# A change to a kernel

A Trainium2 kernel in Tile. Each change is traced through the code before it is run; then its result is given, and at the end why.

## The inputs

From the reference program:

~~~python
D_MODEL = 1024
BATCH = 1
SEQ = 2048
DEPTH = 1
HEAD_DIM = 64
A_Q_HEADS = 8
A_KV_HEADS = 2
A_WINDOW = 128
B_GROUPS = ((128, 1), (512, 4), (2048, 16))
B_HEADS_PER_GROUP = 8
A_WIDTH = A_Q_HEADS * HEAD_DIM
B_WIDTH = B_HEADS_PER_GROUP * HEAD_DIM
N_BRANCHES = 2
N_BUCKETS = 32
MAX_DISTANCE = 1024
REL_HEADS = A_Q_HEADS + len(B_GROUPS) * B_HEADS_PER_GROUP
PROJ_SIZES = (A_WIDTH, A_KV_HEADS * HEAD_DIM, A_KV_HEADS * HEAD_DIM,
              len(B_GROUPS) * B_WIDTH, len(B_GROUPS) * B_WIDTH, len(B_GROUPS) * B_WIDTH,
              A_WIDTH, B_WIDTH, N_BRANCHES * D_MODEL)
IN_WIDTH = sum(PROJ_SIZES)
EPS = 1e-6
NEG_INF = -1e30
kernel_name = "hybrid_gated_window_dilated_attention_block"
_drawn_inputs = setup_inputs
def setup_inputs(seed: int = 0) -> dict:
    key = jax.random.key(seed)
    ks = jax.random.split(key, 16)
    f32 = jnp.float32
    x = jax.random.normal(ks[0], (BATCH, SEQ, D_MODEL), f32)
    norm_gain = 1.0 + 0.02 * jax.random.normal(ks[1], (DEPTH, D_MODEL), f32)
    w_in = jax.random.normal(ks[2], (DEPTH, D_MODEL, IN_WIDTH), f32) * D_MODEL ** -0.5
    q_norm_a = 1.0 + 0.02 * jax.random.normal(ks[3], (DEPTH, HEAD_DIM), f32)
    k_norm_a = 1.0 + 0.02 * jax.random.normal(ks[4], (DEPTH, HEAD_DIM), f32)
    q_norm_b = 1.0 + 0.02 * jax.random.normal(ks[5], (DEPTH, HEAD_DIM), f32)
    k_norm_b = 1.0 + 0.02 * jax.random.normal(ks[6], (DEPTH, HEAD_DIM), f32)
    sink_a = 0.5 * jax.random.normal(ks[7], (DEPTH, A_Q_HEADS), f32)
    rel_bias = 0.5 * jax.random.normal(ks[8], (N_BUCKETS, REL_HEADS), f32)
    w_branch_a = jax.random.normal(ks[9], (DEPTH, A_WIDTH, D_MODEL), f32) * A_WIDTH ** -0.5
    w_branch_b = jax.random.normal(ks[10], (DEPTH, B_WIDTH, D_MODEL), f32) * B_WIDTH ** -0.5
    b_merge = 0.1 * jax.random.normal(ks[11], (DEPTH, N_BRANCHES, D_MODEL), f32)
    w_out = jax.random.normal(ks[12], (DEPTH, D_MODEL, D_MODEL), f32) * D_MODEL ** -0.5
    return {"x": x, "norm_gain": norm_gain, "w_in": w_in, "q_norm_a": q_norm_a,
            "k_norm_a": k_norm_a, "q_norm_b": q_norm_b, "k_norm_b": k_norm_b,
            "sink_a": sink_a, "rel_bias": rel_bias, "w_branch_a": w_branch_a,
            "w_branch_b": w_branch_b, "b_merge": b_merge, "w_out": w_out}
def setup_inputs(seed=0):
    import zlib
    import numpy as np
    out = dict(_drawn_inputs(seed))
    spreads = {}
    factors = {'norm_gain': 8.0,
     'q_norm_a': 8.0,
     'k_norm_a': 8.0,
     'q_norm_b': 8.0,
     'k_norm_b': 8.0,
     'sink_a': 8.0,
     'rel_bias': 3.027,
     'b_merge': 8.0}
    for name, (base, spread) in spreads.items():
        noise = np.random.default_rng([zlib.crc32(name.encode()), seed]).standard_normal(out[name].shape)
        drawn = base * np.exp(spread * noise) if base else spread * noise
        out[name] = jnp.asarray(drawn.astype(out[name].dtype))
    for name, factor in factors.items():
        out[name] = (out[name] * factor).astype(out[name].dtype)
    return out
~~~

## The kernel

This version passes the check below. Parts that the changes do not touch are left out, as marked.

~~~python
from contextlib import ExitStack
import heapq
import numpy as np
import concourse.bass as bass
import concourse.tile as tile
from concourse import mybir
from concourse.masks import make_identity
F32 = mybir.dt.float32
F16 = mybir.dt.float16
I32 = mybir.dt.int32
U16 = mybir.dt.uint16
BF16 = mybir.dt.bfloat16
AF = mybir.ActivationFunctionType
OP = mybir.AluOpType
AX = mybir.AxisListType
PSUM = bass.MemoryType.PSUM
DRAM = bass.MemoryType.DRAM
S = 2048
D = 1024
NT = S // 128
NCH = D // 128
HD = 64
EPS = 1e-6
DIL = (1, 4, 16)
QKE = 2.0 ** -22
PSC = 2.0 ** 14
VSC = 2.0 ** -20
SX = 2.0 ** 10
SE = S + 256
DCS = (3, 1, 5, 0, 4, 2, 7)
NG = 6
KP = 13
def unit_order():
    us = [("A", 0, 0)]
    for p in range(4):
        us.append(("B", p, 1))
        if p == 0:
            us.append(("A", 1, 0))
        us.append(("B", p, 2))
        us.append(("B", p, 0))
    return us
UNITS = unit_order()
# ... lines 43 to 48 stand in the diff
LV = {'A': 1.111, 'B': 1.829}
OUT = 0.007
B_LAST = 0.763
DRAIN = 0.8
A_MERGE = (0.085, 0.258, 0.51, 0.671, 1.503, 0.761)
B_MERGE = (-0.037, 0.133, 0.333, 0.507, 0.665, 1.053)
Y_PART = (-0.097, 0.483, 0.709, 0.893, 0.943)
Y_DMA = (-0.097, 0.45, 0.55, 1.05, 1.13, 1.2, 1.25)
Y_MAX_DMA = (0.026, 1.4, 1.45)
GATE = (-0.123, -0.064, 0.329)
W_STEP = (0.4, 0.465, 1.9, 0.445, 4.197, 0.146, 0.342)
# ... lines 60 to 65 stand in the diff
Y_MAX = (0.026, 0.815, 0.839)
Y_MAX_A = (0.026, 1.9, 1.95)
X_LOAD = (15.23, 15.24, 18.98, 18.99, 23.61, 30.1, 23.62, 30.09, 30.58, 30.56, 30.55, 30.57, 33.96, 32.57, 32.55, 34.01)
X_SQ = (18.89, 18.9, 18.99, 19, 24.3, 30.11, 24.51, 30.24, 30.89, 30.62, 30.62, 30.62, 37.13, 44.55, 39.37, 40.39)
X_GROUPS = {(0,): (19.24, 19.72, False), (1,): (19.75, 19.76, False), (2, 3): (19.9, 20.54, False), (4, 5, 6, 7): (30.37, 30.48, False), (8, 9, 10, 11): (30.9, 33.71, False), (12, 13, 14, 15): (44.56, 44.57, False)}
X_PE = {0: (19.73, 'DVE', 19.74, 21.64, 21.65, 19.74, 19.88, 23.62), 1: (19.86, 'DVE', 19.87, 19.88, 21.57, 19.87, 20.18, 23.03), 2: (22.35, 'POOL', 24.76, 25.84, 26.01, 23.48, 25.57, 26.5), 3: (22.91, 'DVE', 23.58, 26.05, 27.83, 24.49, 26.48, 26.92), 4: (30.49, 'DVE', 32.46, 34.41, 34.42, 30.51, 31.01, 32.55), 5: (30.61, 'DVE', 33.39, 33.47, 38.01, 32.03, 32.32, 34.66), 6: (30.49, 'DVE', 34.23, 35.31, 36.43, 37.5, 37.74, 39.35), 7: (30.49, 'DVE', 30.88, 30.89, 31.06, 31.89, 32.12, 35.04), 10: (36.95, 'POOL', 41.96, 45.01, 49.86, 38.74, 45.56, 45.57), 13: (44.58, 'POOL', 50.78, 53.44, 61.29, 48.12, 64.82, 66.98)}
# ... lines 72 to 84 stand in the diff
T_P = ((0, 0.0, 0.268), (1, 8.01, 28.65), (2, 35.855, 62.348), (3, 68.255, 93.4), (4, 105.8, 128.184), (5, 139.531, 166.2))
T_U = (('o', 2, 13.983, 26.516), ('b', 0, 41.0, 46.833), ('o', 3, 55.0, 61.183), ('b', 1, 75.5, 81.0), ('o', 0, 89.5, 95.0), ('a', 0, 110.0, 115.5), ('a', 1, 130.3, 135.5), ('o', 1, 151.4, 158.0))
T_YA = ((152.197, 167.837), (172.5, 182.0), (182.5, 194.0), (2.614, 12.084))
T_YB = {0: (195.0, 206.0), 2: (211.0, 216.5), 1: (0.5, 14.266), 3: (0.2, 4.1)}
T_SET = (187.4, 176.0, 14.0, 7.878)
T_OB = (2.4, 0.1)
T_R = (20.0, 1.2)
T_X = ((1, 1, 0.0), (2, 0, 0.02), (2, 1, 0.04), (0, 0, 0.06), (0, 1, 4.0), (3, 0, 14.0), (3, 1, 15.818))
T_S = (2.0, 11.0, 0.819, 2.184, 0.855, 1.611, 0.716, 1.3, 0.8, 0.842)
T_H = (11.881, 8.209)
T_GATE = (0.1, 0.008, 0.513, 0.944, 0.964)
T_W = (0.319, 5.5, 1.1, 7.875, 1.443, 16.788, 17.5, 17.998, 0.415, 1.228)
T_WS = (-0.239, 4.6, 0.0, -0.532, 1.582)
T_B = (20.026, 6.501, 2.11, 1.274)
T_C = (0.178, 0.1, 0.75, 1.065, 1.077, 0.1, 0.156, 1.398)
T_A = (7.888, 0.23, 2.0, 1.777, 2.465)
T_M = (42.0, 12.0, 2.0, 2.0, 1.0, 1.0)
T_OUT = (0.1, 0.1, 1.431, 2.0)
FILLS = ((2, None, (2, 2, 4, 5)), (3, 0, (8, 9, 10, 12)), (4, 1, (17, 18, 20, 21)), (5, 2, (24, 25, 26, 28)), (6, 4, (40, 41, 42, 44)), (9, 7, (64, 65, 66, 68)), (7, 10, (88, 89, 90, 92)), (8, 13, (116, 116, 118, 118)))
XT_BUFS = 14
RING = 576
KQ_COPY = 0.45
V_SLOTS = 12
PT_BUFS = 4
N_BIAS_A = 384
N_BIAS_B = 256
def block_kernel(tc, x, w_units, w_gate, w_mrg, w_brn, w_out, w_bra, gain, qkg, sink, bias_a, bias_b, b_merge, out):
    nc = tc.nc
    V = nc.vector
    A = nc.scalar
    G = nc.gpsimd
# ... lines 116 to 120 left out
    wp = es.enter_context(tc.tile_pool(name="wp", bufs=2))
# ... lines 122 to 152 left out
    def raw_tile():
        return wp.tile([128, NCH, 384], F32, name="wraw", bufs=1)
# ... lines 155 to 164 left out
    def w_gain(u, i):
# ... lines 166 to 168 left out
        done.add(("wg", u, i))
# ... lines 170 to 192 left out
    def w_square(u, i):
        raw = wtiles[u][0]
        done.add(("wq", u, i))
        if len(wtiles[u]) == 1:
            wtiles[u] += [wp.tile([128, NCH, 384], F16, name="wh"), wp.tile([128, NCH, 384], F16, name="wl"),
# ... lines 198 to 202 left out
        assert ("wg", u, i) in done
        c = slice(2 * i, 2 * i + 2)
        A.activation(wtiles[u][2][:, c, :256], raw[:, c, :256], AF.Square, accum_out=wtiles[u][3][:, i:i + 1])
    def w_sum(u):
        assert all(("wq", u, i) in done for i in range(4))
# ... lines 208 to 212 left out
    def w_pow(u):
        raw, wh, wl, ps = wtiles[u]
        s, inv = norm_pow(ps)
        wtiles[u] = [raw, s, inv, wh, wl]
# ... lines 217 to 222 left out
    def w_hi(u, i):
        n = 384 if u < NU else 256
        raw, s, inv, wh, wl = wtiles[u]
        if u < NU:
            for c in (2 * i, 2 * i + 1):
                A.activation(wh[:, c, :], raw[:, c, :], AF.Copy, scale=wgs[u][:, c:c + 1])
# ... lines 229 to 232 left out
        A.activation(wh[:, c, :n], raw[:, c, :n], AF.Copy, scale=s[:])
    def w_lo(u, i):
        n = 384 if u < NU else 256
        raw, s, inv, wh, wl = wtiles[u]
        if u < NU:
            for c in (2 * i, 2 * i + 1):
                V.scalar_tensor_tensor(wl[:, c, :], raw[:, c, :], wgs[u][:, c:c + 1], wh[:, c, :], OP.mult, OP.subtract)
        else:
# ... lines 241 to 243 left out
            V.scalar_tensor_tensor(wl[:, c, :n], raw[:, c, :n], s[:], wh[:, c, :n], OP.mult, OP.subtract)
        done.add(("w", u, i))
        if all(("w", u, k) in done for k in range(4)):
# ... lines 247 to 298 left out
    def tproj(ps, wh, wl, c0, q, nch=NCH, XHt=XH, XLt=XL, ch0=0):
        for f in tproj_list(ps, wh, wl, c0, q, nch, XHt, XLt, ch0):
            f()
    def tproj_list(ps, wh, wl, c0, q, nch=NCH, XHt=XH, XLt=XL, ch0=0):
# ... lines 303 to 305 left out
        for ch in range(ch0, ch0 + nch):
            for w, xx in ((wh, XHt), (wh, XLt), (wl, XHt)):
# ... lines 308 to 324 left out
    def g_square(c, i=None):
# ... lines 326 to 332 left out
        assert all(("gn", c, k) in done for k in ((0, 1) if i is None else (i,)))
# ... lines 334 to 337 left out
    def g_sum(c):
        assert ("gq", c, None) in done or all(("gq", c, k) in done for k in range(2))
# ... lines 340 to 353 left out
    def g_lo(c, i=None):
# ... lines 355 to 358 left out
        if i is None or all(("g", c, k) in done for k in range(2)):
            done.add(("g", c))
    def g_step(c, q):
        assert ("g", c) in done
# ... lines 363 to 366 left out
    def gate_steps(ps, c, q, ih, m):
# ... lines 368 to 378 left out
        def store():
# ... lines 380 to 382 left out
        return tanh, gate, store
    heap, seq = [], [0]
    def at(t, f, *args):
        seq[0] += 1
        heapq.heappush(heap, (t, seq[0], f, args))
    now = [0.0]
    def until(t):
        while heap and heap[0][0] <= t:
            now[0], _, f, args = heapq.heappop(heap)
            f(*args)
    def chain(steps):
        steps = sorted(steps, key=lambda e: e[0])
        done = [0]
        def go(k):
            if done[0] < k or steps[k][1](*steps[k][2:]) is False:
                at(now[0] + .04, go, k)
# ... lines 399 to 484 left out
        ps = pj_p.tile([128, 512], F32, name="pj")
        v = ones[:].bitcast(F16)
        for _ in range(n):
            T.matmul(ps[:, 0:256], lhsT=v[:, 0:128], rhs=v, start=True, stop=True)
    for t in range(NT):
        at(X_LOAD[t], x_load, t)
        at(X_SQ[t], x_square, t)
    at(X_GN, lambda: nc.sync.dma_start(out=gn[:], in_=gain))
    at(X_END[0], small_loads)
    for g, (b, d, pool) in X_GROUPS.items():
        at(b, x_stats, g)
        at(d, x_newton, g, pool)
    for t, (b, engine, *steps) in X_PE.items():
        at(b, x_scale, t, engine)
        for k, d in enumerate(steps):
            at(d, (x_turn, x_hi, x_lo)[k % 3], t, k // 3)
    for t, (b, bt, d, dt) in X_DMA.items():
        at(b, x_hi_rows, t)
        at(bt, x_turn_rows, t, 0)
        at(d, x_lo_rows, t)
        at(dt, x_turn_rows, t, 1)
    for t in range(2):
        for k in range(2):
            at(X_END[0] + 1.2 * (2 * t + k), x_again, t, (XH, XL)[k])
    for b, n in X_WARM:
        at(b, warm, n)
    for c, (ld, gg, gs, gsum, gp_, gh_, gl_) in X_G.items():
        for i in range(2):
            at(ld[i], g_load, c, None, (i,))
        chain([(gg[i], g_gain, c, i) for i in range(2)] + [(gs[i], g_square, c, i) for i in range(2)]
              + [(gsum, g_sum, c), (gp_, g_pow, c)]
              + [(gh_[i], g_hi, c, i) for i in range(2)] + [(gl_[i], g_lo, c, i) for i in range(2)])
    for i in range(4):
        at(X_W["ld"][i], w_load, 0, (i,))
    chain([(X_W["wg"][i], w_gain, 0, i) for i in range(4)] + [(X_W["ws"][i], w_square, 0, i) for i in range(4)]
          + [(X_W["wsum"], w_sum, 0), (X_W["wp"], w_pow, 0)]
          + [(X_W["wh"][i], w_hi, 0, i) for i in range(4)] + [(X_W["wl"][i], w_lo, 0, i) for i in range(4)])
    at(X_END[1], head_gain, 0)
    at(X_END[1] + 1.5, head_gain, 1)
    at(X_END[1] + 3, small_scales)
    banks = {}
    for pos, c, q, halves in X_MM:
        until(pos)
        if (c, q) not in banks:
            banks[c, q] = pj_p.tile([128, 512], F32, name="pj")
        ps = banks[c, q]
        assert ("g", c) in done and all(("x", t, h) in done for i in halves for t in (4 * q + 2 * i, 4 * q + 2 * i + 1) for h in range(2))
        n = 256 * len(halves)
        o = 256 * halves[0]
        mm = [(ch, w, X) for ch in range(NCH) for w, X in ((0, XH), (0, XL), (1, XH))]
        for k, (ch, w, X) in enumerate(mm):
            until(pos + n / 512 * 5.24 * k / 24)
            T.matmul(ps[:, o:o + n], lhsT=gw[c][w][:, ch, :], rhs=X[:, ch, 512 * q + o:512 * q + o + n], start=(k == 0), stop=(k == 23))
        if halves[-1] == 1:
            tanh, gate, store = gate_steps(ps, c, q, gw[c][2], None)
            at(X_EV[q, c][0], tanh)
            at(X_EV[q, c][1], gate)
            at(X_EV[q, c][1] + X_TH, store)
    until(1e9)
    st.close()
    wk = main.enter_context(tc.tile_pool(name="wk", bufs=2, reuse_waits="tile"))
    bp = main.enter_context(tc.tile_pool(name="bp", bufs=1, reuse_waits="tile"))
    def xclass(X, g, r):
        return X[:].rearrange("p c (j d) -> p c d j", d=DIL[g])[:, :, r, :]
    class Unit:
        def __init__(self, u):
            self.kind, self.idx, self.g = UNITS[u]
            self.u = u
            assert ("w", u) in done
            self.wh, self.wl = wtiles[u][3:5]
# ... lines 555 to 589 left out
                self.bias = b
                nc.sync.dma_start(out=b[:], in_=bias_a[self.idx])
            else:
                self.bias = b[:].rearrange("p a b -> p (a b)")[:, :2 * N_BIAS_B].rearrange("p (a b) -> p a b", a=2)
                nc.sync.dma_start(out=self.bias[:], in_=bias_b[self.idx, self.g])
        def bias_scale(self):
            V.tensor_scalar(self.bias[:], self.bias[:], NSIG[self.br][:], None, OP.mult)
    def drain(t):
        return min(t, NPAIR + 1 + DRAIN * (t - NPAIR - 1))
    def subset(X, un, r, c):
        o = (128 * c or S // un.d) - 64 if un.shift else 128 * c
        return xclass((XH, XL)[X], un.g, r)[:, :, o:o + 128]
    ring = wk.tile([128, 6, 2 * RING], F16, name="kq", bufs=1)
    blocks = [0]
    vring = wk.tile([128, V_SLOTS, 2, 130], F16, name="vt", bufs=1)
    vfree = list(range(V_SLOTS))
    G.memset(vring[:, :, :, HD:HD + 1], 2.0 ** -14)
    class Pair:
        def __init__(self, un, subsets):
            self.un, self.subsets = un, subsets
            self.nh = un.nq + un.nk
            self.ps, self.vt = {}, {}
        def matmuls(self, i):
            un, (r, c) = self.un, self.subsets[i]
            self.ps[i] = ps = pj_p.tile([128, 512], F32, name="pj")
            out = []
            h, lo = subset(0, un, r, c), subset(1, un, r, c)
            for ch in range(NCH):
                for lhs, rhs in ((h, un.wh), (h, un.wl), (lo, un.wh)):
                    k = len(out)
# ... lines 620 to 632 stand in the diff
            n = self.nh * HD
            A.activation(self.rw[:, n * i:n * i + n], self.ps[i][:, :n], AF.Copy)
        def v_hi(self, i):
            w = self.nh * HD
            nv = self.un.nv
            k = vfree.pop(0)
            vt = vring[:, k]
            self.un.slot[self.subsets[i]] = k
            psv = self.ps[i][:, w:w + nv * HD].rearrange("p (h e) -> p h e", e=HD)
            A.activation(vt[:, :nv, 0:HD], psv, AF.Copy, scale=VSC)
            self.vt[i] = vt, psv
        def v_lo(self, i):
            vt, psv = self.vt[i]
            nv = self.un.nv
            V.scalar_tensor_tensor(vt[:, :nv, 66:130], psv, VSC, vt[:, :nv, 0:HD], OP.mult, OP.subtract)
            self.un.v[self.subsets[i]] = vt
        def square(self):
            n = 2 * self.nh * HD
            self.sp = wk.tile([128, 2, 6, 2, HD], F16, name="spl")
            self.sq = self.sp[:].rearrange("p a b c d -> p (a b c d)").bitcast(F32)
            A.activation(self.sq[:, :n], self.rw[:, :n], AF.Square)
        def stats(self):
            n = 2 * self.nh
            ss = sm.tile([128, 10], F32, name="qss", bufs=4)
            V.tensor_reduce(ss[:, :n], self.sq[:, :n * HD].rearrange("p (h e) -> p h e", e=HD), AX.X, OP.add)
            V.tensor_scalar(ss[:, :n], ss[:, :n], QKE / HD, self.un.eps[:], OP.mult, OP.add)
            self.ss = ss[:, :n], rs_guess(ss[:, :n], n)
        def newton(self):
            n = 2 * self.nh
            self.rr = sm.tile([128, 10], F32, name="qr", bufs=4)
# ... lines 663 to 676 left out
        def lo(self):
# ... lines 678 to 683 left out
        def turn(self):
            un = self.un
            for i, (r, c) in enumerate(self.subsets):
# ... lines 687 to 691 left out
                if un.shift and c % 4 == 0:
                    at(now[0] + KQ_COPY, self.edge, r, c, o)
# ... lines 694 to 698 left out
            elif un.n == 4:
                A.activation(ring[:, :, o + 512:o + 576], ring[:, :, o:o + 64], AF.Copy)
                un.kq[r, 4] = ring, o + 512
            else:
                first = wk.tile([128, 6, 64], F16, name="kq0", bufs=1)
                A.activation(first[:], ring[:, :, o:o + 64], AF.Copy)
                un.kq[r, un.n] = first, 0
            if c and c + 4 == un.n:
                A.activation(ring[:, :un.nq, o + 512:o + 576], un.kq[r, un.n][0][:, :un.nq, :], AF.Copy)
    class Item:
        def __init__(self, un, r, i, h0):
            self.un, self.r, self.i, self.h0 = un, r, i, h0
            n = un.n
            self.p0 = 0
            if un.kind == "A":
                cs = [c for c in (i - 1, i, i + 1) if 0 <= c < n]
                self.keys = [((0, c), 0, 128) for c in cs]
                self.b0 = 128 * (cs[0] - i + 1)
            elif n == 1:
                cs = [0]
                self.keys = [((r, 0), 0, 128)]
                self.b0 = 64
            else:
                cs = [i, (i + 1) % n]
                self.keys = [((r, i), 0 if i else 64, 128), ((r, i + 1), 0, 128 if i + 1 < n else 64)]
                self.b0 = self.p0 = 0 if i else 64
            self.segs = [(r, c) for c in cs]
            self.W = sum(b - a for _, a, b in self.keys)
            self.width = 128 * len(cs)
        def plan(self, s):
# ... lines 729 to 735 stand in the diff
            at(v, self.values)
            at(v + OUT, self.out, v + OUT)
        def room(self):
            un, W, w = self.un, self.W, self.width
            pr = wk.tile([128, 768], F32, name="pr")
            self.pr = pr[:, :2 * w]
            self.pv = self.pr.rearrange("p (h w) -> p h w", h=2)
            if W < w:
                z0 = 0 if self.p0 else W
                G.memset(self.pv[:, :, z0:z0 + w - W], 0.0)
        def logits(self):
            un = self.un
            q, qo = un.kq[self.r, self.i]
            qo += 64 if un.shift else 0
            runs = []
            for s, k0, k1 in self.keys:
                kt, o = un.kq[s]
                if runs and runs[-1][0] is kt and runs[-1][2] == o + k0:
                    runs[-1][2] = o + k1
                else:
                    runs.append([kt, o + k0, o + k1])
            if un.kind == "A":
                self.sv = [s_p.tile([128, 512], F32, name="s")[:, :self.W] for _ in range(2)]
            else:
                t = s_p.tile([128, 512], F32, name="s")
                self.sv = [t[:, self.W * j:self.W * j + self.W] for j in range(2)]
            for j in range(2):
                h = self.h0 + j
                kh = 0 if un.kind == "A" else h
                o = 0
# ... lines 766 to 775 left out
        def maxima(self):
# ... lines 777 to 792 left out
        def lo(self):
# ... lines 794 to 801 left out
        def values(self):
            un, n = self.un, len(self.segs)
            self.po = pv_p.tile([128, 2, 72], F32, name="pv")
            for j in range(2):
                vh = 0 if un.kind == "A" else j
                for k, (p, c0, w) in enumerate(((self.ph, 0, HD + 1), (self.ph, 66, HD), (self.pl, 0, HD + 1))):
                    for s, key in enumerate(self.segs):
                        T.matmul(self.po[:, j, :w], lhsT=p[:, n * j + s, :], rhs=un.v[key][:, vh, c0:c0 + w],
                                 start=(k == 0 and s == 0), stop=(k == 2 and s == n - 1))
            for r, c in self.segs:
                un.uses[r, c] -= 1
                if not un.uses[r, c]:
                    vfree.append(un.slot[r, c])
        def z_load(self):
            un, q = self.un, self.i // 2
            assert all(("z", un.idx, g, r, i) in done for g in (1, 2) for r in range(DIL[g]) for i in range(16 // DIL[g]))
# ... lines 818 to 845 left out
    class YPart:
        def __init__(self, chunk, q, y):
            self.chunk, self.q, self.y = chunk, q, y
        def load(self):
            assert ("gt", self.chunk, self.q) in done
            self.o = gp.tile([128, 512], F32, name="yo", bufs=3)
            nc.sync.dma_start(out=self.o[:], in_=gtd[self.chunk][:, 512 * self.q:512 * self.q + 512])
        def plan(self, t):
            if t > NPAIR + 1 or self.chunk < 4 and self.q % 2:
                end = Y_PART[3]
                steps = list(zip(Y_PART, (self.load, self.turn, self.gate, self.top, self.store)))
            else:
                end = Y_DMA[5]
                steps = list(zip(Y_DMA, (self.load, self.halves, self.turn_halves, self.join, self.gate, self.top, self.store)))
            steps = [(t + d, f) for d, f in steps]
            if self.q == 3:
                steps += [(t + end + d, f) for d, f in zip(Y_MAX if t > NPAIR + 1 else Y_MAX_A if self.chunk < 4 else Y_MAX_DMA, (self.max1, self.max2, self.max3))]
            chain(steps)
# ... lines 864 to 884 left out
        def gate(self):
            if held[0] == self:
                at(now[0] + Y_FREE, self.free)
# ... lines 888 to 892 left out
        def store(self):
# ... lines 894 to 905 left out
    def a_merge(t, un, za, q):
# ... lines 907 to 918 left out
        def factors():
# ... lines 920 to 923 left out
        def product(c):
# ... lines 925 to 927 left out
            YPart(2 * j + c, q, y[:].rearrange("p b h e -> p b (h e)")).plan(t + A_MERGE[3 + c] + A_MERGE[5])
        for d, f in zip(A_MERGE, (exponents, exps, factors)):
# ... lines 930 to 932 left out
    def b_merge_q(t, un, zz, q):
        j = un.idx
        wscs = wb[j].unsqueeze(2).unsqueeze(3).to_broadcast([128, 3, 2, 2])
        nm = zz[:, :, :, :, 65]
        den = zz[:, :, :, :, 64]
        s1 = [128, 2, 2]
        mn, sd = (sm.tile(s1, F32, name=f"bm_{k}", bufs=2) for k in "ns")
        e, ed = (sm.tile([128, 3, 2, 2], F32, name=f"bm_{k}", bufs=2) for k in "ed")
        def collect():
            G.tensor_copy(zz[:, 0, :, :, 65], un.nm[:, 2 * q:2 * q + 2, :])
        def exponents():
            V.tensor_reduce(mn[:], nm.rearrange("p g b h -> p b h g"), AX.X, OP.min)
            V.tensor_tensor(e[:], mn[:].unsqueeze(1).to_broadcast([128, 3, 2, 2]), nm, OP.subtract)
        def exps():
            A.activation(e[:], e[:], AF.Exp)
        def factors():
            V.tensor_tensor(ed[:], e[:], den, OP.mult)
            V.tensor_reduce(sd[:], ed[:].rearrange("p g b h -> p b h g"), AX.X, OP.add)
            V.reciprocal(sd[:], sd[:])
            V.tensor_tensor(e[:], e[:], wscs, OP.mult)
            V.tensor_tensor(e[:], e[:], sd[:].unsqueeze(1).to_broadcast([128, 3, 2, 2]), OP.mult)
        def products():
            for g in range(3):
                zv = zz[:, g, :, :, 0:HD]
                G.tensor_tensor(zv, zv, e[:, g].unsqueeze(3).to_broadcast([128, 2, 2, HD]), OP.mult)
        def sums():
            if q % 2 == 0:
                un.y = wk.tile([128, 4, 128], F32, name="ya")
            y = un.y[:, 2 * (q % 2):2 * (q % 2) + 2, :].rearrange("p b (h e) -> p b h e", e=HD)
            V.tensor_tensor(y, zz[:, 0, :, :, 0:HD], zz[:, 1, :, :, 0:HD], OP.add)
            V.tensor_tensor(y, y, zz[:, 2, :, :, 0:HD], OP.add)
# ... lines 964 to 969 stand in the diff
    def window(u):
        v = raw_tile()[:].rearrange("p a b -> p (a b)")
        pre[u] = v[:, :1024].rearrange("p (a b) -> p a b", b=128), v[:, 1024:]
    def piece_load(u, k, j):
        c = slice(512 * j, 512 * j + 512)
        h, i = divmod(k - 4, 2)
        nc.sync.dma_start(out=pre[u][1][:, c], in_=w_bra[k, :, c] if k < 4 else w_out[h, :, 4 * i + j, :])
    def piece_square(u, k, half):
        v = pre[u][1][:, 1024 * half:1024 * half + 1024]
        A.activation(v, v, AF.Square, accum_out=psq[:, 2 * k + half:2 * k + half + 1])
        done.add(("pq", k, half))
    scales = {}
    def piece_sum():
        assert sum(k[0] == "pq" for k in done) == 16
        scales[0] = norm_sum(psq[:], 16)
        return scales[0] is not None
    def piece_pow():
        for k in range(3):
            scales["abo"[k]] = norm_pow(scales[0][:, (0, 4, 8)[k]:(4, 8, 16)[k]])
    imh = ucol()
    def mg_step(q, k):
        ps = pj_p.tile([128, 512], F32, name="pj")
        assert ("w", NU) in done
        return tproj_list(ps, wtiles[NU][3], wtiles[NU][4], 128 * k, q), gate_steps(ps, None, q, imh, 2 * DCS[0] + k)
    wb, fill = {}, {}
    for u in range(NU + 1):
        t = 8 * u
        steps = [(t + W_STEP[0] + B_GAP[0] * i, w_load, u + 1, (i,)) for i in range(4)]
        for i in range(4):
            steps += [(t + W_STEP[2] - W_STEP[6] + W_STEP[3] * i, w_gain, u + 1, i),
                      (t + W_STEP[2] + W_STEP[3] * i, w_square, u + 1, i),
                      (t + W_STEP[4] + W_STEP[3] * i, w_hi, u + 1, i),
                      (t + W_STEP[4] + W_STEP[5] + W_STEP[3] * i, w_lo, u + 1, i)]
        chain(steps + [(t + d, f, u + 1) for d, f in zip(W_MAX, (w_sum, w_pow))])
    for c, u, slots in FILLS:
        for q, k in enumerate(slots):
            fill.setdefault(k, []).append((g_step, c, q))
        if c == 2:
            continue
        t = 8 * u
        at(t + G_PREP[0] - .01, window, u)
        for i in range(2):
            at(t + G_PREP[0] + B_GAP[1] * i, lambda u=u, c=c, i=i: g_load(c, pre[u][0], (i,)))
        chain([(t + G_PREP[1] + .1 * i, g_gain, c, i) for i in range(2)]
              + [(t + d, f, c) for d, f in zip(G_PREP[2:6] + (G_PREP[6] + G_LATE.get(c, 0),), (g_square, g_sum, g_pow, g_hi, g_lo))])
    for k in range(8):
        u = 3 + k
        t = 8 * u
        if all(w != u for _, w, _ in FILLS):
            at(t + G_PREP[0] - .01, window, u)
        for j in range(4):
            at(t + N_PREP[0] + B_GAP[2] * j, piece_load, u, k, j)
        for half in range(2):
            at(t + N_PREP[1 + half], piece_square, u, k, half)
    chain([(98.0, piece_sum), (98.3, piece_pow)])
    for q in range(4):
        fill.setdefault(NPAIR + q, []).extend((mg_step, q, k) for k in range(2))
    def x_sums(ts, p, c):
        v1, v2, v3, v4 = (sx[:, i].rearrange("p a b -> p (a b)").bitcast(F32) for i in range(4))
        def whole(o, ch, tok):
            tok += 512 * p
            V.tensor_tensor(o, XH[:, ch, tok:tok + 512], XL[:, ch, tok:tok + 512], OP.add)
        def hi(v, i):
# ... lines 1033 to 1039 stand in the diff
        steps = ((whole, v1, c, 1024), (whole, v2, c + 4, 1024), (V.tensor_tensor, v2, v1, v2, OP.add), (hi, v2, 0),
                 (whole, v3, c, 0), (V.tensor_tensor, v1, v3, v1, OP.subtract), (lo, v2, 0), (hi, v1, 2),
                 (V.tensor_tensor, v3, v2, v3, OP.subtract), (hi, v3, 1), (whole, v4, c + 4, 0), (lo, v1, 2),
                 (V.tensor_tensor, v4, v4, v3, OP.subtract), (lo, v3, 1), (hi, v4, 3), (lo, v4, 3))
        for k, (f, *args) in enumerate(steps):
            at(ts[k], f, *args)
    def spread(n, parts):
        total = sum(b - a for a, b in parts)
        out = []
        for k in range(n):
            d = total * k / n
            for a, b in parts:
                if d < b - a:
                    out.append(a + d)
                    break
                d -= b - a
        return out
    def xs_early():
        for o, p, i, c, n in ((0, 0, 1, 0, 4), (4, 1, 2, 2, 2), (6, 1, 0, 3, 1)):
            assert all(("xs", p, i, c + k) in done for k in range(n))
            nc.sync.dma_start(out=sx[:, o:o + n], in_=xsd[p][:, i, c:c + n])
    at(X_SUM[2], xs_early)
    times = spread(128, X_SUM[0])
    for k in range(8):
        x_sums(times[16 * k:16 * k + 16], k // 4, k % 4)
    un, nxt = None, 0.0
    t = 0
    while t < NPAIR or heap or any(k >= t for k in fill):
        u, j = divmod(t, 8)
        steps = [(f, args) for f, *args in fill.pop(t, [])]
        if u < NU:
            if j == 0:
                un = Unit(u)
                at(t + .02, un.bias_load)
                at(t + .6, un.scales)
                at(t + .9, un.bias_scale)
# ... lines 1076 to 1082 stand in the diff
                step = .25 if un.kind == "A" else .5
                nxt = max(nxt, t + LS)
                it.plan(nxt)
                nxt += step
            streams = [(e[0] - t, pair.matmuls, 0, None), (e[1] - e[0], pair.matmuls, 1, None)]
        else:
            streams = []
        streams += [(5.2 / (7.8 * (u < NU) + 5.2 * len(steps)), f, None, args) for f, args in steps]
        pos = t
        for share, f, i, args in streams:
            until(pos)
            if args is None:
                mm, after = f(i), ()
            else:
                mm, after = f(*args)
            for k, m in enumerate(mm):
                until(pos + share * k / len(mm))
                m()
            pos += share
            for k, a in enumerate(after):
                at(pos + GATE[k], a)
        until(t + .999)
        if t == NPAIR - 2:
            V.tensor_scalar(imh[:], wtiles[NU][2][:], 0.5 / SX, None, OP.mult)
        t += 1
    main.close()
    sm = es.enter_context(tc.tile_pool(name="sms", bufs=2))
    fin = ExitStack()
    gps = ExitStack()
    gy_p, gx_p = (gps.enter_context(tc.tile_pool(name=f"g{z}", bufs=b, space=PSUM)) for z, b in (("y", 2), ("x", 4)))
    taken = [6]
# ... lines 1114 to 1138 left out
    def turn(name, bufs, *keys):
        f = fifo.setdefault(name, [])
        assert len(f) < bufs or all(k in done for k in f[-bufs]), (name, f[-bufs:])
        f.append(keys)
    def y_tile(pool, c, q, *keys):
        turn("yq" if pool is yq else "yg", 4 if pool is yq else 5, *keys)
        v = pool.tile([128, 512], F32, name={yq: "yq"}.get(pool, "yg"))[:]
        nc.sync.dma_start(out=v, in_=ytd[c][:, 512 * q:512 * q + 512])
        return v
    def y_part(tl, t, q, home, pool, *free):
# ... lines 1149 to 1151 left out
        def hi(c):
            if c == 4:
                assert all(k in done for k in free), q
                YB[q] = home()
            A.activation(YB[q][:, 0, c - 4, :], v[c], AF.Copy, scale=ys[c][:])
        def lo(c):
            V.scalar_tensor_tensor(YB[q][:, 1, c - 4, :], v[c], ys[c][:], YB[q][:, 0, c - 4, :], OP.mult, OP.subtract)
            done.add(("y", c, q))
        for c in range(4, 8):
            at(tl + .001 * c, load, c)
            at(t + T_Y[1] * (c - 4), hi, c)
            at(t + T_Y[1] * (c - 4) + T_Y[0], lo, c)
    def y_blocks(tl, t, qp, i, pool):
        v, d = [], T_Y[2 + 2 * qp if i == 0 else 3]
        def load():
# ... lines 1167 to 1169 left out
            assert all(("ur", k) in done for k in range(len(T_U) - 1)) and (qp == 0 or all(("ya", 0, 1, b) in done for b in range(7)))
# ... lines 1171 to 1173 left out
        def begin():
            assert all(("gs", NG - 1, p, S1 if i else S3) in done for p in range(2)) if qp else \
                len(units) == len(T_U) and all(("u", k) in done for k, (z, j) in enumerate(units) if (z == "o") == (i == 0))
            b11, b12, b21, b22 = v
            sub = {0: [(b11, b12, b11)], 1: [(b12, b22, b12), (b22, b22, b11)], 2: [(b21, b21, b22)]}
            for n, (b, x) in enumerate(((B11, b11), (B22, b22), (B21, b21), (T1, b11), (T3, b12), (T2, b22), (N4, b21))):
                hi, lo = split(*(w[:, b, 2 * qp + i, :] for w in wt), x, yas)
                at(t + d * n, hi)
                at(t + d * n + T_B[3], lambda lo=lo, b=b: (lo(), done.add(("ya", qp, i, b))))
                for o in sub.get(n, ()):
# ... lines 1184 to 1219 left out
    def run(steps):
        if next(steps, run) is not run:
            at(now[0] + T_R[1], run, steps)
# ... lines 1223 to 1228 left out
    def split(hi, lo, v, scale):
        return (lambda: A.activation(hi, v, AF.Copy, scale=scale[:]),
                lambda: V.scalar_tensor_tensor(lo, v, scale[:], hi, OP.mult, OP.subtract))
    units, ub = [], {}
    def u_load(kind, j):
        assert all(("ur", k) in done for k in range(min(len(units), len(T_U) - 2)))
# ... lines 1235 to 1244 left out
    def u_blocks(t0, kind, j):
        def first(f):
            def g():
                n = units.index((kind, j))
                assert all(("u", k) in done for k in range(n) if (units[k][0] == "o") == (kind == "o")) and ("ur", n - 1 if kind == "o" and n < len(T_U) - 1 else n - 2) in done or n < 2
# ... lines 1250 to 1253 left out
        if kind == "b":
            def put(c):
                hi, lo = split(*(w[:, c, 1, :] for w in wt), rawb[:, c, :], rho[4 + c])
                assert all(("u", k) in done for k in range(units.index((kind, j))))
                hi()
                at(t0 + T_B[2] * c + T_B[3], last(lo) if c == 3 else lo)
            def store():
# ... lines 1261 to 1265 left out
            at(t0 + T_B[2] * 3 + T_B[3] + 2, store)
            return
        if kind == "o":
# ... lines 1269 to 1274 left out
            def store():
# ... lines 1276 to 1278 left out
        else:
# ... lines 1280 to 1285 left out
            def store():
# ... lines 1287 to 1289 left out
        for i, (b, v) in enumerate(sq):
            hi, lo = split(view(wt[0], b), view(wt[1], b), v, scale)
            at(t0 + T_B[2] * i, first(hi) if i == 0 else hi)
            at(t0 + T_B[2] * i + T_B[3], last(lo) if i == 6 else lo)
            for o in sub.get(i, ()):
                at(t0 + T_B[2] * i + T_B[3] + .05, lambda o=o: V.tensor_tensor(*o))
        at(t0 + T_B[2] * 6 + T_B[3] + 2, store)
    def b_back(h, k, b0, b1):
        assert all(("b", j) in done for j in (2 * h, 2 * h + 1))
# ... lines 1299 to 1301 left out
    def set_load(j, k):
        assert all((n, j) in done for n in ("wa", "wb"))
        assert all(("gg", 4 + j, p) in done for p in range(2)) if j == k else j or all(("tw", 5, b) in done for b in (T1, T2, T3, N4)) and ("w", NU + 6) in done
        if j == k:
            v = [wp.tile([128, 6, 512], F16, name=n) for n in ("wh", "wl")]
# ... lines 1307 to 1309 left out
        else:
            u = (f2b if j else wp).tile([128, 11, 512], F16, name="wset" if j else "wraw", bufs=1)
# ... lines 1312 to 1331 left out
    def xs_load(p, i):
        assert all(("xs", p, i, c) in done for c in range(4))
# ... lines 1334 to 1348 left out
    def w_sums(t, n):
        u = NU + 1 + n
        def begin():
            assert ("w", u) in done
            raw, s, inv, wh, wl = wtiles[u]
# ... lines 1354 to 1364 left out
            for k, (b, o, x, y) in enumerate(((T1, o1, b12, b11), (T3, o3, b22, b12), (T2, o2, b22, o1), (N4, o4, b21, o2))):
                h, l = ([w[:, 4 * k:4 * k + 4, 256:384] for w in (wh, wl)] if k < 2 else [t2[i][:, k - 2] for i in range(2)])
# ... lines 1367 to 1371 left out
                at(now[0] + T_S[3] * k, lambda o=o, x=x, y=y: V.tensor_tensor(o, x, y, OP.subtract))
                at(now[0] + T_S[3] * k + T_S[4], lambda h=h, o=o, q=q: A.activation(h, o, AF.Copy, scale=q[:]))
                at(now[0] + T_S[3] * k + T_S[5], low)
        at(t, begin)
    def gate_group(n, p):
        dc, u = DCS[n + 1], NU + 1 + n
        raw, s, inv, wh, wl = wtiles[u]
# ... lines 1379 to 1383 left out
        def weight(bl, ch):
            if bl in (T1, T2, T3, N4):
                assert ("tw", n, bl) in done, (n, bl)
                return [w[:, ch, :] for w in tw[n, bl]]
            assert ("w", u) in done
            i, j = {B11: (0, 0), B21: (4, 0), B22: (4, 1)}[bl]
            return [w[:, i + ch, 128 * j:128 * j + 128] for w in (wh, wl)]
        def products(ps, x, bl, first):
# ... lines 1392 to 1398 left out
        def gate(o, v, k, q, late):
            at(now[0] + late, lambda: A.activation(o, v, AF.Tanh, bias=bmh[:, 8 * k + dc:8 * k + dc + 1], scale=ims[n][:]))
            at(now[0] + late + T_S[6], lambda: nc.sync.dma_start(out=mgd[2 * dc + k][:, 512 * (q + p):512 * (q + p) + 512], in_=o))
# ... lines 1402 to 1412 left out
        steps = [("x", A11, B11, lambda ps: copy("a", ps)), ("y", S1, T1, None), ("x", S2, T2, lambda ps: copy("c", ps)),
                 ("z", A12, B21, lambda ps: plus("a", 0, 0, ps)),
                 ("x", S3, T3, lambda ps: (copy("d", ps), at(now[0] + T_S[9], plus, "d", 1, 2, banks["y"]))),
# ... lines 1416 to 1424 left out
        for z, x, bl, f in steps:
# ... lines 1426 to 1429 left out
            e = job(2.6, products(ps, x, bl, first))
# ... lines 1431 to 1482 left out
    def a_blocks(t0, ch, qp):
        a11, a21, a12, a22 = kept[ch, qp], kept[ch, qp + 2], kept[ch + 4, qp], kept[ch + 4, qp + 2]
        turn("ms", 1, *(("lo", qp, ch, b) for b in range(7)))
        t = f2.tile([128, 512], F32, name="ms", bufs=1)[:]
        def store(mm, b):
# ... lines 1488 to 1490 left out
        def put(b, v):
            turn("mm", 5, ("m", qp, ch, b))
            mm = f2.tile([128, 4, 2, 128], F16, name="mm", bufs=5)
            hi, lo = split(mm[:, :, 0, :], mm[:, :, 1, :], v.rearrange("p (g t) -> p g t", g=4), inv_m)
            hi()
            yield
            lo()
            done.add(("lo", qp, ch, b))
            at(now[0] + T_A[4], store, mm, b)
# ... lines 1500 to 1502 left out
        after = {0: (a11, t, a11, OP.subtract), 2: (a12, a12, a11, OP.subtract)}
# ... lines 1504 to 1513 left out
    def m_load(pool, g, bufs):
        assert all(("m", g // 4, ch, b) in done for ch in range(4) for b in range(7))
# ... lines 1516 to 1518 left out
        for i, b in enumerate((A11, S1, S2, S3, A12, S4, A22)):
            at(now[0] + T_M[5] * i, part, b)
    def gate_load(dc, q, k):
        turn(("kp", "fg1")[k], (KP, 3)[k], *([("mg", dc, q)] if k else [("lo", q % 2, dc % 4, b) for b in range(7)]))
# ... lines 1523 to 1526 left out
    def product(dc, q, k, src):
# ... lines 1528 to 1530 left out
        if ("g", dc, q, 1 - k) in done:
            at(now[0] + T_GATE[2], merge, dc, q)
    def merge(dc, q):
# ... lines 1534 to 1538 left out
        left[p] = left.get(p, 0) + 1
        if left[p] == 4:
            at(now[0] + T_A[0], a_blocks, now[0] + T_A[0], *p)
    def b_list(ps, j, e, q):
        assert all(("y", c, q) in done for c in range(4, 8))
# ... lines 1544 to 1546 left out
    def a_list(ps, j, qp, a, b, first):
        assert all(("ya", qp, i, b) in done for i in range(2))
# ... lines 1549 to 1560 left out
    for z, n in steps:
# ... lines 1562 to 1565 left out
        else:
            qp, j = quads[n]
            e, q = {"2": (0, 0), "7": (1, 2), "4": (1, 0), "3": (0, 2)}.get(z, (None, None))
# ... lines 1569 to 1580 left out
    def plus(z, n, ps, dc, q):
        V.tensor_tensor(sv[z][:], ps[:], sv[z][:], OP.add)
        at(now[0] + T_C[7], lambda: (product(dc, q, 0, sv[z][:]), done.add(("sv", z, n))))
# ... lines 1584 to 1640 left out
    def group(g):
        assert all(("wt", h, k) in done for h in range(2) for k in range(2))
        x11, x12, x21, x22 = (xr[g, i, h] for i in range(2) for h in range(2))
        p1, u2 = (wp.tile([128, 512], F32, name=k) for k in ("wh", "wl"))
# ... lines 1645 to 1651 left out
        def store(i, h):
            nc.sync.dma_start(out=out[128 * g + 1024 * i:128 * g + 1024 * i + 128, 512 * h:512 * h + 512],
                              in_=xr[g, i, h][:])
        later = ((A11, B11, lambda ps: (copy(p1, ps), add(x11, p1))),
                 (S1, T1, lambda ps: (copy(p5, ps), add(x12, p5), add(x22, p5))),
                 (S2, T2, lambda ps: (plus(u2, ps, p1), add(x12, u2))),
                 (S3, T3, lambda ps: (plus(u3, ps, u2), add(x21, u3), add(x22, u3), store(1, 1))),
                 (A12, B21, lambda ps: (plus(x11, ps, x11), store(0, 0))),
                 (S4, B22, lambda ps: (plus(x12, ps, x12), store(0, 1))),
                 (A22, N4, lambda ps: (plus(x21, ps, x21), store(1, 0))))
# ... lines 1662 to 1729 left out
def kernel(**inputs):
# ... lines 1731 to 1734 left out
    for name, a in zip(_INS, _layout(**{k: np.asarray(v) for k, v in inputs.items()})):
# ... lines 1736 to 1743 left out
~~~

## The check

Each version is built for the chip and then run in the instruction-level simulator with its race detector on. The run must end, and the outputs must be finite and agree with the reference within bounds. A version can fail by a data race, a semaphore race, a deadlock, NaN or inf, wrong values, a read of memory that it has not written, or a refusal by the build. The simulator fills memory that was never written with NaN and refuses most reads of bytes that still belong to an earlier tile. Tile gives a tile its slot at its first write; tiles of one tag take their slots in the order in which the code first writes them, while other ready work may be reordered; a deadlock over slots is found when the kernel is built.

## Change 1, to the kernel above

~~~diff
--- before.py
+++ after.py
@@ -43,6 +43,9 @@
 NU = len(UNITS)
 NPAIR = 8 * NU
 EVAC = (0.015, 0.025, 0.099)
+V_LO = {(13, 1): 0.027, (39, 1): 0.027, (63, 1): 0.027, (87, 1): 0.027, (40, 0): 0.026, (64, 0): 0.026, (88, 0): 0.026, (94, 1): 0.027}
+N_LO = {62: 1.03, 86: 1.03, 38: 1.03, 93: 1.03}
+I_MAX = {27: 14.031, 127: 64.031, 175: 88.031}
 NORM = (0.028, 0.136, 0.32, 0.626, 0.744, 0.904, 0.962, 1.033, 1.118)
 LS = 2.887
 LAGS = {'A': (-0.21, 0.002, 0.019, 0.144, 0.276, 0.337, 0.417), 'B': (-0.156, -0.001, 0.042, 0.169, 0.19, 0.379, 0.525)}
@@ -60,6 +63,7 @@
 W_MAX = (3.762, 3.892)
 G_PREP = (5.907, 6.882, 7.102, 7.671, 7.712, 7.812, 7.942)
 N_PREP = (6.3, 7.15, 7.753)
+F_LATE = {39: 0.2, 63: 0.2, 87: 0.2}
 B_GAP = (0.4, 0.138, 0.231)
 Y_FREE = 0.15
 G_LATE = {6: 0.2, 9: 0.2, 7: 0.2}
@@ -72,13 +76,14 @@
 X_DMA = {8: (37.42, 37.43, 43.39, 43.4), 9: (36.06, 36.07, 39.46, 46.11), 11: (34.85, 36.01, 38.39, 38.4), 12: (45.91, 47.44, 48.36, 51.17), 14: (48.63, 56.1, 63.34, 63.35), 15: (46.56, 62.9, 60.99, 62.9)}
 X_GN = 18.97
 X_G = {0: [(18.9, 19.5), (18.98, 19.51), (18.99, 19.52), 20.36, 21.01, (22.18, 21.66), (24.66, 24.75)], 1: [(22.79, 23.6), (24.47, 23.69), (24.48, 24.31), 24.64, 24.67, (25.93, 25.62), (26.36, 26.13)], 2: [(34.02, 34.03), (37.02, 41.25), (44.25, 45.42), 47.43, 64.83, (67.54, 81.0), (67.55, 81.01)]}
-X_W = {'ld': [32.56, 33.99, 33.97, 33.98], 'wg': [37.1, 37.13, 48.78, 36.57], 'ws': [47.23, 63.91, 63.05, 53.79], 'wsum': 66.92, 'wp': 67.32, 'wh': [71.31, 71.02, 67.33, 67.96], 'wl': [74.9, 77.74, 79.0, 70.09]}
+X_W = {'ld': [32.56, 33.99, 33.97, 33.98], 'wg': [37.1, 37.13, 48.78, 36.57], 'ws': [47.23, 63.91, 63.05, 53.79], 'wsum': 66.92, 'wp': 67.32, 'wh': [71.31, 71.02, 67.33, 67.96], 'wl': [70.09, 74.9, 79.2, 79.3]}
 X_BANK = {(0, 0): 's', (0, 1): 's', (1, 0): 's', (1, 1): 'pv', (2, 1): 'pv', (3, 0): 's', (3, 1): 'pv', (2, 0): 's', (4, 1): 's', (7, 0): 'pv', (7, 1): 'pv', (5, 1): 's', (4, 0): 's', (5, 0): 'pv', (6, 0): 's', (6, 1): 's', (10, 1): 's', (10, 0): 'pv', (13, 1): 's', (13, 0): 'pv'}
 X_MM = ((24.96, 0, 0, (0,)), (26.37, 1, 0, (0,)), (28.74, 0, 0, (1,)), (34.42, 1, 0, (1,)), (40.35, 0, 1, (0, 1)), (40.36, 1, 1, (0, 1)), (53.58, 0, 2, (0, 1)), (63.4, 1, 2, (0, 1)), (73.93, 0, 3, (0, 1)), (74.84, 1, 3, (0, 1)))
 X_EV = {(0, 0): (33.0, 34.18), (0, 1): (35.07, 38.26), (1, 0): (45.63, 45.64), (1, 1): (55.06, 62.89), (2, 0): (66.33, 66.34), (2, 1): (65.75, 65.76), (3, 0): (77.45, 77.47), (3, 1): (77.29, 86.83)}
 X_WARM = ((6.01, 46), (19.8, 14), (20.47, 25))
 X_END = (68.1, 71.1, 75.1)
 X_TH = 1.2
+S_LATE = {(0, 0, 1): 0.55}
 X_SC = (0.25, 0.25, 0.25, 0.0625)
 X_SUM = ((3, 14.5), (19, 33), (48, 60.5), (71.5, 84.5), (97, 108)), 0.35, 109.0
 T_Y = (0.742, 1.3, 1.696, 1.75, 4.0)
@@ -620,13 +625,14 @@
                     out.append(lambda lhs=lhs, rhs=rhs, ch=ch, k=k: T.matmul(
                         ps[:, :384], lhsT=lhs[:, ch, :], rhs=rhs[:, ch, :], start=(k == 0), stop=(k == 23)))
             return out
-        def plan(self, e):
+        def plan(self, t, e):
+            assert EVAC[0] < EVAC[1] < min(V_LO.values()) and NORM[5] < min(N_LO.values()) and max(N_LO.values()) < NORM[7]
             for i in range(2):
-                for d, f in zip(EVAC, (self.evac_qk, self.v_hi, self.v_lo)):
+                for d, f in zip((*EVAC[:2], V_LO.get((t, i), EVAC[2])), (self.evac_qk, self.v_hi, self.v_lo)):
                     at(e[i] + d, f, i)
             steps = (self.square, self.stats, self.newton, self.scale, self.gain, self.hi, self.lo, self.swap, self.turn)
             for d, f in zip(NORM, steps):
-                at(e[1] + d, f)
+                at(e[1] + (N_LO.get(t, d) if f == self.lo else d), f)
         def evac_qk(self, i):
             if i == 0:
                 self.rw = wk.tile([128, 640], F32, name="rw")
@@ -729,7 +735,8 @@
             un = self.un
             steps = (self.room, self.logits, self.maxima, self.exps, self.hi, self.lo, self.turn)
             for d, f in zip(LAGS[un.kind], steps):
-                at(drain(s + d), f)
+                x = drain(s + d)
+                at(I_MAX.get(int(2 * x), x) if f == self.maxima else x, f)
             v = drain(s + LV[un.kind])
             if un.kind == "B" and un.g == 0 and self.i % 2 == 0:
                 at(v - .05, self.z_load)
@@ -964,6 +971,7 @@
             if q % 2:
                 YPart(4 + j, q // 2, un.y).plan(t + B_MERGE[5] * (B_LAST if t > NPAIR + 1 else 1))
         for d, f in zip(B_MERGE, (collect, exponents, exps, factors, products, sums)):
+            d += F_LATE.get(int(t), 0) * (f in (factors, products))
             at(t + d * (B_LAST if t > NPAIR + 1 else 1), f)
     psq = us.tile([128, 16], F32, name="psq")
     pre = {}
@@ -1033,7 +1041,7 @@
             A.activation(sx[:, 4 + i % 3, 0], v, AF.Copy, scale=X_SC[i])
         def lo(v, i):
             V.scalar_tensor_tensor(sx[:, 4 + i % 3, 1], v, X_SC[i], sx[:, 4 + i % 3, 0], OP.mult, OP.subtract)
-            at(now[0] + X_SUM[1], store, i)
+            at(now[0] + S_LATE.get((p, c, i), X_SUM[1]), store, i)
         def store(i):
             nc.sync.dma_start(out=xsd[p][:, i, c], in_=sx[:, 4 + i % 3])
             done.add(("xs", p, i, c))
@@ -1076,7 +1084,7 @@
             subs = [divmod(2 * j + i, un.n) for i in range(2)]
             pair = Pair(un, subs)
             e = [t + 3.9 / (7.8 + 5.2 * len(steps)), t + 7.8 / (7.8 + 5.2 * len(steps))]
-            pair.plan(e)
+            pair.plan(t, e)
             new = [(r, b) for r, c in subs for b in ([c - 1] if c else []) + ([c] if c == un.n - 1 else [])]
             items = [Item(un, r, b, h0) for r, b in new for h0 in ((0, 2) if un.kind == "A" else (0,))]
             for it in items:
~~~

### Trace

1. The hunks, in the diff's order.
 - New `V_LO`, `N_LO`, `I_MAX`: host-side emission times for `v_lo`, `Pair.lo` and `Item.maxima`.
 - New `F_LATE`: a 0.2 delay of `factors` and `products` in `b_merge_q`, for t of 39, 63 and 87.
 - `X_W['wl']` goes from `[74.9, 77.74, 79.0, 70.09]` to `[70.09, 74.9, 79.2, 79.3]`. It times `w_lo(0, i)`, which touches tags `wh`, `wl` and `wraw` of pool `wp`.
 - New `S_LATE`: a later `store` of `sx` slot 5 to `xsd[0][:, 1, 0]`.
 - `Pair.plan(t, e)` with an assert on the constants, and its call `pair.plan(t, e)`.
 - `Item.plan`: the time of `maxima` passes through `I_MAX`.
 - `b_merge_q`: adds `F_LATE`.
 - `lo` in `x_sums`: uses `S_LATE`.

2. `V_LO`: does `v_lo` still follow `v_hi`, which sets `self.vt[i]`? `v_hi` runs at e[i] + 0.025; the smallest new value is 0.026. `v_lo` reads `vt[:, :nv, 0:HD]` that the activation wrote, and `psv`. The new assert, 0.015 < 0.025 < 0.026, holds, so the order is kept. The pairs concerned have t of 13, 39, 40, 63, 64, 87, 88 and 94. Only the moment of emission moves earlier.

3. `N_LO`: `lo` moves from 0.962 to 1.03. `hi` is at `NORM[5]` = 0.904 and `swap` at `NORM[7]` = 1.033. Bound-method comparison `f == self.lo` is by equality, so the match works, and the assert 1.03 < 1.033 passes. The order hi, lo, swap, turn is unchanged.

4. `I_MAX`: can `maxima` slip past `exps` of the same item?
 - Unit 0 is A. At t=7 the pair's c are 14 and 15, so b is 13, 14, 15 and there are 6 items at 0.25 from 7 + 2.887 = 9.887; `nxt` ends at 11.387.
 - Unit 1 is B with n = 4. At t=8 there is one item at 11.387, and `nxt` becomes 11.887. At t=9 there are three, at 11.887, 12.387 and 12.887. At t=10 there is one at 13.387; its maxima time 13.429 gives int 26, so it does not match.
 - At t=11 the first item has s = 13.887. Its maxima time is 13.929, int(27.858) = 27, so it moves to 14.031. `logits` is at 13.886 and `exps` at 14.056. The next item has int 28.
 - For 127 and 175 the same phase gives 63.929 to 64.031 and 87.929 to 88.031, with `exps` at 64.056 and 88.056.
 The order inside each moved item stands.

5. `F_LATE`: with t of 39 and its fraction, `factors` goes to 0.707 and `products` to 0.865. `exps` is at 0.333 and `sums` at 1.053. `e` is written by `exps`, then read by `factors` and `products`, then `zz` by `sums`. This closes on those four numbers, since 0.333 < 0.707 < 0.865 < 1.053.

6. `S_LATE`: the entry (0, 0, 1) is read as `(p, c, i)`. The slot is 4 + 1 % 3 = 5. Within one `x_sums` the i values are 0, 2, 1, 3; i = 3 shares slot 4 with i = 0, while slot 5 has only i = 1. The next `hi(.., 1)` belongs to the next c, sixteen steps later, and 16 steps of `spread` over about 64.5 / 128 each are some 8 units. A delay of 0.55 stays well before it. `xs_early` asserts `done` at 109.0, far after.

7. `X_W['wl']`: which chunk does each `w_lo` read, and has `w_hi` of that chunk been issued?
 - The writer: `w_hi(0, i)` does, for `c in (2 * i, 2 * i + 1)`, `A.activation(wh[:, c, :], raw[:, c, :], AF.Copy, scale=wgs[u][:, c:c + 1])`.
 - The reader: `w_lo(0, i)` does `V.scalar_tensor_tensor(wl[:, c, :], raw[:, c, :], wgs[u][:, c:c + 1], wh[:, c, :], OP.mult, OP.subtract)` on the same c.
 - `wh` times are unchanged: i=0 at 71.31, i=1 at 71.02, i=2 at 67.33, i=3 at 67.96.
 - Before the change: i=0 74.9 after 71.31; i=1 77.74 after 71.02; i=2 79.0 after 67.33; i=3 70.09 after 67.96. All four are in order.
 - After it: i=0 at 70.09, before 71.31. i=1 at 74.9, i=2 at 79.2 and i=3 at 79.3 are after their writers.

8. Does `chain` repair the order? It does `steps = sorted(steps, key=lambda e: e[0])` and step k waits for `done[0] < k`, the earlier steps in time order. The tail is therefore w_pow 67.32, w_hi 2 at 67.33, w_hi 3 at 67.96, **w_lo 0 at 70.09**, w_hi 1 at 71.02, w_hi 0 at 71.31, w_lo 1, w_lo 2, w_lo 3. A postponed step delays the later ones but cannot reorder them. The visible `w_lo` has no assert on a `w_hi` entry for u < NU; u = 0 and NU = 14, so that branch runs.

9. Could another instruction have filled `wh[:, 0:2, :]` for u = 0? `w_square` writes `wtiles[u][2]`, which in the list [raw, wh, wl, ps] is `wl`, not `wh`. `w_pow` only reorders the list in its printed lines. `w_hi(0, 2)` and `w_hi(0, 3)` write chunks 4 to 7, which give the tile its slot but leave chunks 0 to 3 unwritten. So `w_lo(0, 0)` reads chunks 0 and 1 of a new tile before any printed write. Those bytes are either never written (NaN) or an earlier tile's. Tile orders accesses as traced, so the late `w_hi(0, 0)` becomes a write after that read, not its source; no race results.

10. Is the bad value replaced later? `wl` chunks 0 and 1 are written by `w_lo(0, 0)` alone, and `done.add(("w", 0, 0))` lets `Unit(0)` take them. Every `h, un.wl` matmul with ch 0 and 1 of unit 0 consumes them, so NaN would also spread from there.

11. Weighing: steps 2 to 6 keep each producer ahead of its consumer. Step 7 is certain on every schedule: a read of `wh` chunks 0 and 1 ahead of the activation that writes them. The read itself comes before any NaN it could spread. The forecast is a read of unwritten memory; NaN on the way is the nearest alternative label.

Verdict before the run: it reads memory that it has not written, or goes out of bounds (chance of passing: 4 in 100).

### Result

The version read memory that it had not written, or went out of bounds.

~~~text
RuntimeError: Attempt to read data for sbuf tensor wh_758 (id: 100) accessed memory that's uninitialized
~~~

## Trying a fix

Step 7 found it. The message's `wh_758` is likely unit 0's `wh` tile, still unwritten in chunks 0 and 1 when `w_lo(0, 0)` at 70.09 reads it. Entry 0 needs a time after 71.31; giving 70.09 back to i=3 keeps all four new times.

~~~diff
--- before.py
+++ after.py
@@ -77,5 +77,5 @@
 X_GN = 18.97
 X_G = {0: [(18.9, 19.5), (18.98, 19.51), (18.99, 19.52), 20.36, 21.01, (22.18, 21.66), (24.66, 24.75)], 1: [(22.79, 23.6), (24.47, 23.69), (24.48, 24.31), 24.64, 24.67, (25.93, 25.62), (26.36, 26.13)], 2: [(34.02, 34.03), (37.02, 41.25), (44.25, 45.42), 47.43, 64.83, (67.54, 81.0), (67.55, 81.01)]}
-X_W = {'ld': [32.56, 33.99, 33.97, 33.98], 'wg': [37.1, 37.13, 48.78, 36.57], 'ws': [47.23, 63.91, 63.05, 53.79], 'wsum': 66.92, 'wp': 67.32, 'wh': [71.31, 71.02, 67.33, 67.96], 'wl': [70.09, 74.9, 79.2, 79.3]}
+X_W = {'ld': [32.56, 33.99, 33.97, 33.98], 'wg': [37.1, 37.13, 48.78, 36.57], 'ws': [47.23, 63.91, 63.05, 53.79], 'wsum': 66.92, 'wp': 67.32, 'wh': [71.31, 71.02, 67.33, 67.96], 'wl': [74.9, 79.2, 79.3, 70.09]}
 X_BANK = {(0, 0): 's', (0, 1): 's', (1, 0): 's', (1, 1): 'pv', (2, 1): 'pv', (3, 0): 's', (3, 1): 'pv', (2, 0): 's', (4, 1): 's', (7, 0): 'pv', (7, 1): 'pv', (5, 1): 's', (4, 0): 's', (5, 0): 'pv', (6, 0): 's', (6, 1): 's', (10, 1): 's', (10, 0): 'pv', (13, 1): 's', (13, 0): 'pv'}
 X_MM = ((24.96, 0, 0, (0,)), (26.37, 1, 0, (0,)), (28.74, 0, 0, (1,)), (34.42, 1, 0, (1,)), (40.35, 0, 1, (0, 1)), (40.36, 1, 1, (0, 1)), (53.58, 0, 2, (0, 1)), (63.4, 1, 2, (0, 1)), (73.93, 0, 3, (0, 1)), (74.84, 1, 3, (0, 1)))
~~~

Each `w_lo` now follows its `w_hi`: 74.9 after 71.31, 79.2 after 71.02, 79.3 after 67.33 and 70.09 after 67.96. The sorted chain keeps that order even when a step is postponed. No tile or count is added, and the last `w_lo` stays at 79.3. The remaining risk is a fault hidden behind this early one, in the retimed maxima, merges or stores; their printed orders hold, so a pass is likely. Chance of passing: 92 in 100.

The patched version passed the check.

The run confirms that retiming `w_lo` alone removes the fault and that the failing tile was unit 0's `wh`; it says nothing of a chip, where it was not run. The patch cures the fault and gives up only the ascending order of `'wl'`; the other hunks passed together, none alone. "Entry 0 needs a time after 71.31" holds only while `'wh'` stays: moving its entry 0 to a time between `w_pow` at 67.32 and 70.09 would also put the writer first.

## Why change 1 failed

The deciding rule comes from the code: `chain` issues by time alone, so the times in `X_W` must put each writer before its reader, and `w_lo` asserts nothing about `w_hi` in its printed lines. Before the change only the times protected the four pairs. On a chip (not run) `wl` chunks 0 and 1 would be formed from whatever SBUF held, so by the code the harm is real.

The trace in hindsight. The forecast was right. Step 7 decided it, with step 8 showing that `chain` does not restore the order. Four statements are false.
- Step 6, "about 64.5 / 128": the parts of `X_SUM[0]` sum to 11.5 + 14 + 12.5 + 13 + 11 = 62, so 16 steps are 7.75.
- Step 9, "`w_pow` only reorders the list": its printed lines also call `norm_pow(ps)` and put `s` and `inv` in the place of `ps`; they do not write `wh`, so the step's conclusion stands.
- Step 10, "written by `w_lo(0, 0)` alone": `w_square` also writes `wtiles[u][2]`, which is `wl`, as step 9 itself says.
- Step 10, "`done.add(("w", 0, 0))` lets `Unit(0)` take them": `Unit` asserts `("w", u)`, and the test before it wants all four parts.

The result settles step 9's open choice: the bytes were uninitialized, not reported as another tile's.

To carry over. When per-chunk emission times are retimed or sorted, compare each reader's entry with its writer's entry at the same index, since `chain` orders by time alone.
